# Moving the adaLN attention-gate accumulation for two column blocks from the Vector engine to GpSimd

A Trainium2 kernel in Tile, reviewed for correctness before it was run.

## The reference

~~~python
import math
import jax, jax.numpy as jnp
from jax import lax
import numpy as np
D_MODEL = 2048
BATCH = 1
SEQ = 256
DEPTH = 1
N_DIFF_HEADS = 8
DIFF_QK_DIM = 64
DIFF_V_DIM = 2 * DIFF_QK_DIM
N_DSA_HEADS = 8
DSA_HEAD_DIM = 128
N_IDX_HEADS = 16
IDX_DIM = 64
INDEX_TOPK = 256
D_FF = ((8 * D_MODEL // 3 + 255) // 256) * 256
ROPE_THETA = 500000.0
ROPE_FRACTION = 4
Q_BLOCK = 128
ADA_CHUNKS = 6
RMS_EPS = 1e-6
DIFF_Q = N_DIFF_HEADS * 2 * DIFF_QK_DIM
DIFF_K = N_DIFF_HEADS * 2 * DIFF_QK_DIM
DIFF_V = N_DIFF_HEADS * DIFF_V_DIM
DSA_Q = N_DSA_HEADS * DSA_HEAD_DIM
DSA_K = DSA_HEAD_DIM
DSA_V = DSA_HEAD_DIM
IDX_Q = N_IDX_HEADS * IDX_DIM
IDX_K = IDX_DIM
IDX_W = N_IDX_HEADS
PROJ_SIZES = (DIFF_Q, DIFF_K, DIFF_V, DSA_Q, DSA_K, DSA_V, IDX_Q, IDX_K, IDX_W)
PROJ_TOTAL = sum(PROJ_SIZES)
MIX_WIDTH = DIFF_V + N_DSA_HEADS * DSA_HEAD_DIM
kernel_name = "hybrid_diffattn_dsa_swiglu_adaln"
def rms_norm(x, g):
    xf = x.astype(jnp.float32)
    y = xf * lax.rsqrt(jnp.mean(xf * xf, axis=-1, keepdims=True) + RMS_EPS)
    return (y * g.astype(jnp.float32)).astype(x.dtype)
def rope_tables(positions, rot_dim):
    inv_freq = ROPE_THETA ** (-(jnp.arange(0, rot_dim, 2, dtype=jnp.float32) / rot_dim))
    ang = positions.astype(jnp.float32)[..., None] * inv_freq
    return jnp.cos(ang), jnp.sin(ang)
def partial_rope(x, positions):
    d = x.shape[-1]
    rot = d // ROPE_FRACTION
    cos, sin = rope_tables(positions, rot)
    cos, sin = cos[:, :, None, :], sin[:, :, None, :]
    xr = x[..., :rot].astype(jnp.float32)
    x1, x2 = xr[..., : rot // 2], xr[..., rot // 2:]
    rotated = jnp.concatenate([x1 * cos - x2 * sin, x2 * cos + x1 * sin], axis=-1)
    return jnp.concatenate([rotated.astype(x.dtype), x[..., rot:]], axis=-1)
def differential_attention(q1, q2, k1, k2, v, lam):
    B, S, H, dq = q1.shape
    scale = dq ** -0.5
    key_pos = jnp.arange(S)
    def block(i):
        start = i * Q_BLOCK
        qb1 = lax.dynamic_slice_in_dim(q1, start, Q_BLOCK, axis=1)
        qb2 = lax.dynamic_slice_in_dim(q2, start, Q_BLOCK, axis=1)
        q_pos = start + jnp.arange(Q_BLOCK)
        mask = key_pos[None, :] <= q_pos[:, None]
        s1 = jnp.einsum('bqhd,bkhd->bhqk', qb1, k1).astype(jnp.float32) * scale
        s2 = jnp.einsum('bqhd,bkhd->bhqk', qb2, k2).astype(jnp.float32) * scale
        p1 = jax.nn.softmax(jnp.where(mask, s1, -jnp.inf), axis=-1)
        p2 = jax.nn.softmax(jnp.where(mask, s2, -jnp.inf), axis=-1)
        attn = p1 - lam * p2
        return jnp.einsum('bhqk,bkhd->bqhd', attn.astype(v.dtype), v)
    out = lax.map(block, jnp.arange(S // Q_BLOCK))
    return out.transpose(1, 0, 2, 3, 4).reshape(B, S, H, v.shape[-1])
def indexed_sparse_attention(q, k, v, iq, ik, iw, k_top):
    B, S, H, D = q.shape
    scale = D ** -0.5
    key_pos = jnp.arange(S)
    def block(i):
        start = i * Q_BLOCK
        qb = lax.dynamic_slice_in_dim(q, start, Q_BLOCK, axis=1)
        iqb = lax.dynamic_slice_in_dim(iq, start, Q_BLOCK, axis=1)
        iwb = lax.dynamic_slice_in_dim(iw, start, Q_BLOCK, axis=1)
        q_pos = start + jnp.arange(Q_BLOCK)
        mask = key_pos[None, :] <= q_pos[:, None]
        logits = jnp.einsum('bqhd,bkd->bqhk', iqb, ik).astype(jnp.float32)
        score = jnp.einsum('bqhk,bqh->bqk', jax.nn.relu(logits), iwb.astype(jnp.float32))
        score = jnp.where(mask[None], score, -jnp.inf)
        _, sel = lax.top_k(score, k_top)
        valid = sel <= q_pos[None, :, None]
        k_sel = jax.vmap(lambda kb, ib: kb[ib])(k, sel)
        v_sel = jax.vmap(lambda vb, ib: vb[ib])(v, sel)
        s = jnp.einsum('bqhd,bqkd->bhqk', qb, k_sel).astype(jnp.float32) * scale
        s = jnp.where(valid[:, None], s, -jnp.inf)
        p = jax.nn.softmax(s, axis=-1)
        return jnp.einsum('bhqk,bqkd->bqhd', p.astype(v.dtype), v_sel)
    out = lax.map(block, jnp.arange(S // Q_BLOCK))
    return out.transpose(1, 0, 2, 3, 4).reshape(B, S, H, D)
def setup_inputs(seed: int = 0) -> dict:
    key = jax.random.key(seed)
    ks = jax.random.split(key, 20)
    f32 = jnp.float32
    def nrm(k, shape, scale):
        return jax.random.normal(k, shape, f32) * scale
    def gain(k, shape):
        return 1.0 + 0.05 * jax.random.normal(k, shape, f32)
    x = jax.random.normal(ks[0], (BATCH, SEQ, D_MODEL), f32)
    c = jax.random.normal(ks[1], (BATCH, D_MODEL), f32)
    offset = jax.random.randint(ks[2], (BATCH, 1), 0, 1024, dtype=jnp.int32)
    positions = (jnp.arange(SEQ, dtype=jnp.int32)[None, :] + offset).astype(jnp.int32)
    return {
        "x": x,
        "c": c,
        "positions": positions,
        "w_ada": nrm(ks[3], (DEPTH, D_MODEL, ADA_CHUNKS * D_MODEL), 0.5 * D_MODEL ** -0.5),
        "b_ada": nrm(ks[4], (DEPTH, ADA_CHUNKS * D_MODEL), 0.02),
        "g_attn_pre": gain(ks[5], (DEPTH, D_MODEL)),
        "g_attn_post": gain(ks[6], (DEPTH, D_MODEL)),
        "g_ffn_pre": gain(ks[7], (DEPTH, D_MODEL)),
        "g_ffn_post": gain(ks[8], (DEPTH, D_MODEL)),
        "w_in": nrm(ks[9], (DEPTH, D_MODEL, PROJ_TOTAL), D_MODEL ** -0.5),
        "lambda_q1": nrm(ks[10], (DEPTH, DIFF_QK_DIM), 0.1),
        "lambda_k1": nrm(ks[11], (DEPTH, DIFF_QK_DIM), 0.1),
        "lambda_q2": nrm(ks[12], (DEPTH, DIFF_QK_DIM), 0.1),
        "lambda_k2": nrm(ks[13], (DEPTH, DIFF_QK_DIM), 0.1),
        "g_diff_sub": gain(ks[14], (DEPTH, DIFF_V_DIM)),
        "w_o": nrm(ks[15], (DEPTH, MIX_WIDTH, D_MODEL), MIX_WIDTH ** -0.5),
        "w_gate": nrm(ks[16], (DEPTH, D_MODEL, D_FF), D_MODEL ** -0.5),
        "w_up": nrm(ks[17], (DEPTH, D_MODEL, D_FF), D_MODEL ** -0.5),
        "w_down": nrm(ks[18], (DEPTH, D_FF, D_MODEL), D_FF ** -0.5),
    }
def reference(x, c, positions, w_ada, b_ada, g_attn_pre, g_attn_post, g_ffn_pre,
              g_ffn_post, w_in, lambda_q1, lambda_k1, lambda_q2, lambda_k2,
              g_diff_sub, w_o, w_gate, w_up, w_down):
    B, S, _ = x.shape
    k_top = min(INDEX_TOPK, S // 4)
    offsets = [0]
    for sz in PROJ_SIZES:
        offsets.append(offsets[-1] + sz)
    idx_w_scale = (N_IDX_HEADS ** -0.5) * (IDX_DIM ** -0.5)
    for l in range(DEPTH):
        mod = jax.nn.silu(c) @ w_ada[l] + b_ada[l]
        shift_a, scale_a, gate_a, shift_f, scale_f, gate_f = jnp.split(mod, ADA_CHUNKS, axis=-1)
        h = rms_norm(x, g_attn_pre[l]) * (1.0 + scale_a[:, None]) + shift_a[:, None]
        proj = h @ w_in[l]
        parts = [proj[..., offsets[i]:offsets[i + 1]] for i in range(len(PROJ_SIZES))]
        d_q, d_k, d_v, s_q, s_k, s_v, i_q, i_k, i_w = parts
        d_q = d_q.reshape(B, S, N_DIFF_HEADS, 2, DIFF_QK_DIM)
        d_k = d_k.reshape(B, S, N_DIFF_HEADS, 2, DIFF_QK_DIM)
        q1 = partial_rope(d_q[..., 0, :], positions)
        q2 = partial_rope(d_q[..., 1, :], positions)
        k1 = partial_rope(d_k[..., 0, :], positions)
        k2 = partial_rope(d_k[..., 1, :], positions)
        d_v = d_v.reshape(B, S, N_DIFF_HEADS, DIFF_V_DIM)
        lam_init = 0.8 - 0.6 * math.exp(-0.3 * l)
        lam = (jnp.exp(jnp.sum(lambda_q1[l].astype(jnp.float32) * lambda_k1[l].astype(jnp.float32)))
               - jnp.exp(jnp.sum(lambda_q2[l].astype(jnp.float32) * lambda_k2[l].astype(jnp.float32)))
               + lam_init)
        diff_out = differential_attention(q1, q2, k1, k2, d_v, lam)
        diff_out = rms_norm(diff_out, g_diff_sub[l]) * (1.0 - lam_init)
        diff_out = diff_out.reshape(B, S, DIFF_V)
        s_q = partial_rope(s_q.reshape(B, S, N_DSA_HEADS, DSA_HEAD_DIM), positions)
        s_k = partial_rope(s_k.reshape(B, S, 1, DSA_HEAD_DIM), positions)[:, :, 0]
        i_q = partial_rope(i_q.reshape(B, S, N_IDX_HEADS, IDX_DIM), positions)
        i_k = partial_rope(i_k.reshape(B, S, 1, IDX_DIM), positions)[:, :, 0]
        i_w = i_w * idx_w_scale
        dsa_out = indexed_sparse_attention(s_q, s_k, s_v, i_q, i_k, i_w, k_top)
        dsa_out = dsa_out.reshape(B, S, N_DSA_HEADS * DSA_HEAD_DIM)
        mixed = jnp.concatenate([diff_out, dsa_out], axis=-1) @ w_o[l]
        x = x + gate_a[:, None] * rms_norm(mixed, g_attn_post[l])
        h = rms_norm(x, g_ffn_pre[l]) * (1.0 + scale_f[:, None]) + shift_f[:, None]
        ff = (jax.nn.silu(h @ w_gate[l]) * (h @ w_up[l])) @ w_down[l]
        x = x + gate_f[:, None] * rms_norm(ff, g_ffn_post[l])
    return x
_drawn_inputs = setup_inputs
def setup_inputs(seed=0):
    import zlib
    import numpy as np
    out = dict(_drawn_inputs(seed))
    spreads = {}
    factors = {'g_attn_post': 3.584,
     'g_ffn_pre': 2.887,
     'g_ffn_post': 3.92,
     'lambda_q1': 8.0,
     'lambda_q2': 2.864,
     'g_diff_sub': 4.143}
    for name, (base, spread) in spreads.items():
        noise = np.random.default_rng([zlib.crc32(name.encode()), seed]).standard_normal(out[name].shape)
        drawn = base * np.exp(spread * noise) if base else spread * noise
        out[name] = __import__('jax').numpy.asarray(drawn.astype(out[name].dtype))
    for name, factor in factors.items():
        out[name] = (out[name] * factor).astype(out[name].dtype)
    return out
~~~

## The kernel before

This version passed the check below.

~~~python
import math
from contextlib import ExitStack
import numpy as np
import concourse.bacc as _bacc
import concourse.bass as bass
import concourse.tile as tile
from concourse import mybir
from concourse.bass_utils import run_bass_kernel_spmd as _run
from concourse.masks import make_identity
from concourse._compat import with_exitstack
F32 = mybir.dt.float32
F32R = mybir.dt.float32r
I32 = mybir.dt.int32
BF16 = mybir.dt.bfloat16
AF = mybir.ActivationFunctionType
ALU = mybir.AluOpType
AX = mybir.AxisListType
PSUM = bass.MemoryType.PSUM
P = 128
S = 256
T = 2
D = 2048
KT = D // P
NPROJ = 5456
DFF = 5632
EPS = 1e-6
NEG = -(2.0 ** 100)
TOPK = min(256, S // 4)
C_DQ, C_DK, C_DV, C_SQ, C_SK, C_SV, C_IQ, C_IK, C_IW = (
    0, 1024, 2048, 3072, 4096, 4224, 4352, 5376, 5440)
LAM_INIT = 0.8 - 0.6 * math.exp(-0.3 * 0)
IDX_SCALE = (16 ** -0.5) * (64 ** -0.5)
INV_FREQ = [float(np.float32(500000.0 ** (-(2 * i) / 32.0))) for i in range(16)]
TWO_PI = 2.0 * math.pi
GROUPS = (1, 1, 2, 4, 8)
GA_DVE = (2, 3)
F_DVE = (2,)
A_DVE = ()
X_AT = (512, 1024, 2048)
PIN = True
RATE = (1, 1, 1, 2)
ATT = 1
FRATE = 2
RAW = 6
WB = 3
AHEAD = 3
GF_EVERY = 2
NSPLIT = 2
NCOLS = 113
CW1 = 6.28125
CW2 = 0.0019350051879882812
CW3 = TWO_PI - CW1 - CW2
class Packed:
    def __init__(self, flat):
        self.flat, self.at, self.loads = flat, 0, []
    def take(self, k0, nk, c0, n):
        a, self.at = self.at, self.at + P * nk * n
        self.loads.append((a, k0, nk, c0, n))
        return self.flat[a:self.at].rearrange("(p k n) -> p k n", k=nk, n=n)
    def lay_out(self, w):
        o = np.empty(w.size, w.dtype)
        assert self.at == w.size
        for a, k0, nk, c0, n in self.loads:
            v = w[k0 * P:(k0 + nk) * P, c0:c0 + n].reshape(nk, P, n)
            o[a:a + P * nk * n] = v.transpose(1, 0, 2).reshape(-1)
        return o
@with_exitstack
def layer(ctx, tc, x, vecs, positions, w_ada, b_ada, g_attn_post, g_ffn_post, w_in, lambda_q1,
          lambda_k1, lambda_q2, lambda_k2, w_o, w_gate, w_up, w_down, out):
    nc = tc.nc
    PE, DVE, ACT, POOL, SP = nc.tensor, nc.vector, nc.scalar, nc.gpsimd, nc.sync
    uid = [0]
    def nm(s):
        uid[0] += 1
        return f"{s}{uid[0]}"
    const = ctx.enter_context(tc.tile_pool(name="const", bufs=1))
    wp = ctx.enter_context(tc.tile_pool(name="wp", bufs=1))
    big = ctx.enter_context(tc.tile_pool(name="big", bufs=1))
    mmp = ctx.enter_context(tc.tile_pool(name="mmp", bufs=4, space=PSUM))
    trp = ctx.enter_context(tc.tile_pool(name="trp", bufs=3, space=PSUM))
    adp = ctx.enter_context(tc.tile_pool(name="adp", bufs=1, space=PSUM))
    def mm_bank():
        return mmp.tile([P, 512], F32, tag="mm", name=nm("mm"))
    def tr_bank():
        return trp.tile([P, 512], F32, tag="tr", name=nm("tr"))
    def ct(shape, name, dt=F32):
        return const.tile(shape, dt, tag=name, name=name)
    ident = ct([P, P], "ident")
    make_identity(nc, ident)
    ones = ct([P, P], "ones")
    POOL.memset(ones, 1.0)
    nhalf = ct([P, 8], "nhalf")
    POOL.memset(nhalf, -0.5)
    M = ct([P, 384], "mask")
    POOL.memset(M, 0.0)
    for c0 in (0, 256):
        POOL.affine_select(out=M[:, c0:c0 + P], in_=M[:, c0:c0 + P], pattern=[[-1, P]],
                           compare_op=ALU.is_ge, fill=NEG, base=0, channel_multiplier=1)
    warm = ct([P, 1], "warm")
    ACT.activation(warm, nhalf[:, 0:1], AF.Silu)
    sel = ct([P, 2], "sel")
    for i in range(2):
        DVE.tensor_reduce(sel[:, i:i + 1], ident[:, i::32], axis=AX.X, op=ALU.add)
    cols = ct([P, NCOLS], "cols")
    SP.dma_start(cols, vecs)
    pos_i = ct([P, T], "pos_i", I32)
    ACT.dma_start(pos_i, positions[0].rearrange("(t p) -> p t", p=P))
    class Halves:
        def __init__(self, name, nk):
            self.parts = [big.tile([P, nk, S], F32R, tag=f"big{i}", name=nm(name)) for i in range(2)]
        def __getitem__(self, at):
            return self.parts[at[1]][(at[0],) + at[2:]]
    xs = big.tile([P, T, D], F32, tag="big0", name="xs")
    xT = big.tile([P, KT, S], F32, tag="big1", name="xT")
    xd = x[0].rearrange("(t p) d -> p t d", p=P)
    for t in range(T):
        SP.dma_start(xs[:, t], xd[:, t])
    gA, bA, gF, bF = cols[:, 16:32], cols[:, 32:64], cols[:, 64:80], cols[:, 80:112]
    csil = ct([P, KT], "csil")
    ACT.activation(csil, cols[:, 0:16], AF.Silu)
    c33 = ct([P, KT, 33], "c33")
    POOL.memset(c33, 0.0)
    DVE.tensor_copy(c33[:, :, 1], csil)
    def rstd(o, ss, n, width, eng=DVE):
        t_ = const.tile([P, n], F32, tag=f"rs{n}", name=nm("rs"), bufs=2)
        eng.tensor_scalar(t_, ss, 1.0 / width, EPS, op0=ALU.mult, op1=ALU.add)
        POOL.tensor_tensor(o, t_, nhalf[:, :n], op=ALU.pow)
    def wload(rows, k0, nk, c0, n, more=None, pin=False):
        raw = wp.tile([P, 2048], F32, tag="raw", name=nm("raw"), bufs=RAW)
        rv = raw[:, :nk * n].rearrange("p (k n) -> p k n", n=n)
        SP.dma_start(rv, rows.take(k0, nk, c0, n))
        parts = {}
        for a in range(0, nk, 2):
            m = min(2, nk - a)
            step = min(n, 1024 // m)
            for b in range(0, n, step):
                w = min(step, n - b)
                if more is not None and a + m == nk:
                    hi = more.tile([P, 1024], F32R, tag="xhi", name=nm("xhi"))
                    lo = more.tile([P, 1024], F32R, tag="xlo", name=nm("xlo"))
                else:
                    hi = wp.tile([P, 1024], F32R, tag="whi", name=nm("whi"), bufs=WB)
                    lo = wp.tile([P, 1024], F32R, tag="wlo", name=nm("wlo"), bufs=WB)
                hv = hi[:, :m * w].rearrange("p (k n) -> p k n", n=w)
                lv = lo[:, :m * w].rearrange("p (k n) -> p k n", n=w)
                src = rv[:, a:a + m, b:b + w]
                made = [ACT.activation(hv, src, AF.Copy),
                        DVE.tensor_tensor(lv, src, hv.bitcast(F32), op=ALU.subtract)]
                if pin:
                    for i in made:
                        tc.keep_in_program_order(i)
                for i in range(m):
                    for q in range(0, w, 512):
                        e = min(q + 512, w)
                        parts[k0 + a + i, (b + q) // 512] = (hv[:, i, q:e], lv[:, i, q:e])
        return parts
    def mm3(ps, L, lk, t, whi, wlo, start, stop, pin=False):
        hi, lo = L[:, 0, lk, t * P:(t + 1) * P], L[:, 1, lk, t * P:(t + 1) * P]
        i = PE.matmul(ps, lhsT=hi, rhs=whi, start=start, stop=False)
        if pin:
            tc.keep_in_program_order(i)
        PE.matmul(ps, lhsT=hi, rhs=wlo, start=False, stop=False)
        PE.matmul(ps, lhsT=lo, rhs=whi, start=False, stop=stop)
    modA = ct([P, 2, KT], "modA")
    modF = ct([P, 2, KT], "modF")
    units, loaded, used, after = [], [0], [0], []
    def ada_block(col0s, n, on_pe, finish, brow=None):
        st = {}
        kk = 2048 // n
        nu = KT // kk
        nb = len(col0s)
        def new_acc(b):
            st["acc", b] = wp.tile([P, 512], F32, tag="aacc", name=nm("aacc"), bufs=2)
        def load(b, u):
            if u == 0 and brow is not None and (b == 0 or not on_pe):
                new_acc(b)
                if not on_pe:
                    POOL.memset(st["acc", b], 0.0)
                SP.dma_start(st["acc", b][0:1], brow)
            raw = wp.tile([P, 2048], F32, tag="raw", name=nm("raw"), bufs=RAW)
            st[b, u] = raw.rearrange("p (k n) -> p k n", n=n)
            SP.dma_start(st[b, u], w_ada.take(u * kk, kk, col0s[b], n))
        def use(b, u):
            if u == 0 and b == 0 and on_pe:
                st["ps"] = adp.tile([P, 512], F32, tag="ad", name=nm("ad"))
            if u == 0 and brow is None and not on_pe:
                new_acc(b)
            for i in range(kk):
                k = u * kk + i
                w = st[b, u][:, i, :]
                if on_pe:
                    j = k % 4
                    extra = brow is not None and j == 0
                    PE.matmul(st["ps"][32 * j:32 * j + 32, :n], lhsT=c33[:, k, 1 - b:33 - b], rhs=w,
                              start=(b == 0 and k < 4), stop=(b == nb - 1 and k >= 12 and not extra),
                              tile_position=(0, 32 * j))
                    continue
                acc = st["acc", b][:, :n]
                if k == 0 and brow is None:
                    DVE.tensor_scalar(acc, w, csil[:, 0:1], None, op0=ALU.mult)
                else:
                    DVE.scalar_tensor_tensor(acc, w, csil[:, k:k + 1], acc, op0=ALU.mult, op1=ALU.add)
            if u == nu - 1 and b == nb - 1:
                if on_pe:
                    if brow is None:
                        new_acc(0)
                    acc = st["acc", 0]
                    if brow is not None:
                        PE.matmul(st["ps"][0:32, :n], lhsT=ident[0:1, 0:32], rhs=acc[0:1, :n],
                                  start=False, stop=True, tile_position=(0, 0))
                    ACT.activation(acc[:, :n], st["ps"][:, :n], AF.Copy)
                    after.append(lambda: finish([acc]))
                else:
                    after.append(lambda: finish([st["acc", b] for b in range(nb)]))
        for b in range(nb):
            for u in range(nu):
                units.append((lambda b=b, u=u: load(b, u), lambda b=b, u=u: use(b, u)))
    def ada_loads():
        while loaded[0] < min(len(units), used[0] + AHEAD):
            units[loaded[0]][0]()
            loaded[0] += 1
    def ada_finish():
        while after:
            after.pop(0)()
    def ada_step(n=1):
        for _ in range(n):
            ada_finish()
            ada_loads()
            if used[0] < len(units):
                units[used[0]][1]()
                used[0] += 1
        ada_loads()
    def ada_until(n):
        if used[0] < n:
            ada_step(n - used[0])
        ada_finish()
    def ada_cols(dst, chunk, bcol, g, col, n, on_pe):
        m, k0 = n // P, col // P
        def finish(accs):
            ps = tr_bank()
            for i in range(m):
                if len(accs) == 1:
                    PE.matmul(ps[:, 2 * i:2 * i + 2], lhsT=accs[0][:, i * P:(i + 1) * P], rhs=sel,
                              start=True, stop=True)
                else:
                    for b in range(2):
                        PE.matmul(ps[:, 2 * i + b:2 * i + b + 1], lhsT=accs[b][:, i * P:(i + 1) * P],
                                  rhs=ones[:, 0:1], start=True, stop=True)
            d = dst[:, :, k0:k0 + m]
            DVE.tensor_tensor(d, ps[:, :2 * m].rearrange("p (m b) -> p b m", b=2),
                              bcol.rearrange("p (b k) -> p b k", b=2)[:, :, k0:k0 + m], op=ALU.add)
            DVE.scalar_tensor_tensor(d[:, 1], d[:, 1], 1.0, g[:, k0:k0 + m], op0=ALU.add, op1=ALU.mult)
        ada_block([chunk * D + col, (chunk + 1) * D + col], n, on_pe, finish)
    def ada_gate(G, chunk, col, on_pe):
        c0 = chunk * D + col
        def finish(accs):
            ps = tr_bank()
            PE.matmul(ps, lhsT=ones, rhs=accs[0], start=True, stop=True)
            DVE.tensor_tensor(G[:, col:col + 512], ps, G[:, col:col + 512], op=ALU.mult)
        ada_block([c0], 512, on_pe, finish, b_ada[0:1, c0:c0 + 512])
    ssx = ct([P, T], "ssx")
    rx = ct([P, T], "rx")
    for t in range(T):
        ACT.activation(xT[:, 8 * t:8 * t + 8], xs[:, t].rearrange("p (k q) -> p k q", q=S), AF.Square, accum_out=ssx[:, t:t + 1])
    rstd(rx, ssx, T, D)
    def x_tiles(k0):
        for t in range(T):
            xc = xs[:, t, k0 * P:(k0 + 4) * P]
            DVE.tensor_scalar(xc, xc, rx[:, t:t + 1], None, op0=ALU.mult)
            tr = tr_bank()
            for i in range(4):
                PE.transpose(tr[:, i * P:(i + 1) * P], xs[:, t, (k0 + i) * P:(k0 + i + 1) * P], ident)
            ACT.activation(xT[:, k0:k0 + 4, t * P:(t + 1) * P],
                           tr.rearrange("p (k q) -> p k q", k=4), AF.Copy)
    x_tiles(0)
    def make_h(H, src, mod, k, qs=slice(0, S), lk=None, on_act=True):
        lk = k if lk is None else lk
        n = qs.stop - qs.start
        hf = wp.tile([P, S], F32, tag="hf", name=nm("hf"), bufs=2)
        hi, lo = H[:, 0, lk, qs], H[:, 1, lk, qs]
        if on_act:
            ACT.activation(hf[:, :n], src, AF.Identity, bias=mod[:, 0, k:k + 1], scale=mod[:, 1, k:k + 1])
            ACT.activation(hi, hf[:, :n], AF.Copy)
        else:
            ACT.activation(hi, src, AF.Identity, bias=mod[:, 0, k:k + 1], scale=mod[:, 1, k:k + 1])
            DVE.tensor_scalar(hf[:, :n], src, mod[:, 1, k:k + 1], mod[:, 0, k:k + 1],
                              op0=ALU.mult, op1=ALU.add)
        DVE.tensor_tensor(lo, hf[:, :n], hi.bitcast(F32), op=ALU.subtract)
    ph1 = ExitStack()
    pp = ph1.enter_context(tc.tile_pool(name="pp", bufs=1))
    PR = pp.tile([P, T, NPROJ], F32, tag="PR", name="PR")
    Hs = {}
    def group_h(gi, k0, nk):
        if gi % 2:
            H = big.tile([P, 2, max(GROUPS[1::2]), S], F32R, tag="big0", name=nm("h"))
        else:
            H = pp.tile([P, 2, max(GROUPS[0::2]), S], F32R, tag="h0", name=nm("h"))
        for k in range(nk):
            make_h(H, xT[:, k0 + k, :], modA, k0 + k, lk=k)
        Hs[gi] = H
    lam_t = ct([P, 2], "lam_t")
    nlam = ct([P, 1], "nlam")
    def rope(t, c0, heads, d):
        rot = d // 4
        f = rot // 2
        n = heads * rot
        xv = PR[:, t, c0:c0 + heads * d].rearrange("p (h d) -> p h d", d=d)[:, :, :rot] \
            .rearrange("p h (s f) -> p h s f", s=2)
        cst, snt = (cs8, sn8) if f == 8 else (cs, sn)
        m1 = pp.tile([P, P], F32, tag="rp1", name=nm("rp1"), bufs=1)
        m2 = pp.tile([P, P], F32, tag="rp2", name=nm("rp2"), bufs=1)
        v1 = m1[:, :n].rearrange("p (h s f) -> p h s f", s=2, f=f)
        v2 = m2[:, :n].rearrange("p (h s f) -> p h s f", s=2, f=f)
        DVE.tensor_tensor(v1, xv, cst[:, t, None, None, :].to_broadcast([P, heads, 2, f]), op=ALU.mult)
        for s in range(2):
            DVE.tensor_tensor(v2[:, :, s, :], xv[:, :, 1 - s, :],
                               snt[:, t, s, None, :].to_broadcast([P, heads, f]), op=ALU.mult)
        DVE.tensor_tensor(xv, v1, v2, op=ALU.add)
    score = pp.tile([P, 384], F32, tag="score", name="score")
    nsel = pp.tile([P, 384], F32, tag="nsel", name="nsel")
    iwS = pp.tile([P, T, 16], F32, tag="iwS", name="iwS")
    ikT = pp.tile([P, S], F32, tag="ikT", name="ikT")
    skT = pp.tile([P, S], F32, tag="skT", name="skT")
    SEG = (slice(0, 128), slice(128, 384))
    acc_started = [False]
    def idx_keys():
        ik2 = pp.tile([P, T, 2, 64], F32, tag="on", name="ik2", bufs=2)
        tr = tr_bank()
        for t in range(T):
            src = PR[:, t, C_IK:C_IK + 64]
            DVE.tensor_copy(ik2[:, t], src[:, None, :].to_broadcast([P, 2, 64]))
            DVE.tensor_scalar(iwS[:, t], PR[:, t, C_IW:C_IW + 16], IDX_SCALE, None, op0=ALU.mult)
            PE.transpose(tr[:, t * P:(t + 1) * P], ik2[:, t].rearrange("p a b -> p (a b)"), ident)
        DVE.tensor_copy(ikT, tr[:, :S])
    def to_T(dst_cols):
        tr = tr_bank()
        for i, (t, c0) in enumerate(dst_cols):
            PE.transpose(tr[:, i * P:(i + 1) * P], PR[:, t, c0:c0 + P], ident)
        n = len(dst_cols) * P
        o = pp.tile([P, 512], F32, tag="qT", name=nm("qT"), bufs=2)
        ACT.activation(o[:, :n], tr[:, :n], AF.Copy)
        return o
    def idx_pairs(p0):
        st = {}
        def s0():
            st["q"] = to_T([(0, C_IQ + p0 * P), (1, C_IQ + p0 * P),
                            (0, C_IQ + (p0 + 1) * P), (1, C_IQ + (p0 + 1) * P)])
        def pair(j):
            sc = [tr_bank() for _ in range(2)]
            for t in range(T):
                for i in range(2):
                    r = slice(64 * i, 64 * i + 64)
                    PE.matmul(sc[i][:, SEG[t]], lhsT=st["q"][r, (2 * j + t) * P:(2 * j + t + 1) * P],
                              rhs=ikT[r, :P * (t + 1)], start=True, stop=True)
            for i in range(2):
                rl = pp.tile([P, 384], F32, tag="pT", name=nm("rl"), bufs=2)
                ACT.activation(rl, sc[i][:, :384], AF.Relu)
                h = 2 * (p0 + j) + i
                for t in range(T):
                    w = iwS[:, t, h:h + 1]
                    if not acc_started[0]:
                        DVE.tensor_scalar(score[:, SEG[t]], rl[:, SEG[t]], w, None, op0=ALU.mult)
                    else:
                        DVE.scalar_tensor_tensor(score[:, SEG[t]], rl[:, SEG[t]], w,
                                                 score[:, SEG[t]], op0=ALU.mult, op1=ALU.add)
                acc_started[0] = True
        return [s0, lambda: pair(0), lambda: pair(1)]
    jobs, newjobs, active = [], [], []
    def attn_step(admit=1):
        for _ in range(admit):
            if jobs:
                active.append(jobs.pop(0))
        for j in list(active):
            j.pop(0)()
            if not j:
                active.remove(j)
    def top_k():
        m8 = pp.tile([P, T, 8], F32, tag="m8", name="m8")
        def head():
            tr = tr_bank()
            for t in range(T):
                PE.transpose(tr[:, t * P:(t + 1) * P], PR[:, t, C_SK:C_SK + P], ident)
            DVE.tensor_copy(skT, tr[:, :S])
            DVE.tensor_tensor(score, score, M, op=ALU.add)
        def rounds(r0):
            for r in range(r0, r0 + 2):
                for t in range(T):
                    src = (score if r == 0 else nsel)[:, SEG[t]]
                    DVE.max(m8[:, t], src)
                    DVE.match_replace(nsel[:, SEG[t]], m8[:, t], src, NEG)
        def tail():
            DVE.tensor_tensor(nsel, nsel, score, op=ALU.is_equal)
            DVE.tensor_scalar(nsel, nsel, NEG, None, op0=ALU.mult)
        return [head] + [lambda r=r: rounds(r) for r in range(0, TOPK // 8, 2)] + [tail]
    mixT = [None]
    mixed = set()
    def scores(mms):
        sc = [tr_bank() for _ in range(2)]
        for t in range(T):
            for i in range(2):
                l, r = mms(i, t)
                PE.matmul(sc[i][:, SEG[t]], lhsT=l, rhs=r, start=True, stop=True)
        return sc
    def softmax_parts(sc, mask, scale):
        s = pp.tile([P, 2, 384], F32, tag="sc", name=nm("s"), bufs=2)
        mn = pp.tile([P, 2, T], F32, tag="mx", name=nm("mx"), bufs=2)
        l = pp.tile([P, 2, T], F32, tag="l", name=nm("l"), bufs=2)
        for i in range(2):
            for t in range(T):
                DVE.tensor_tensor_reduce(out=s[:, i, SEG[t]], in0=sc[i][:, SEG[t]], in1=mask[:, SEG[t]],
                                         scale=-scale, scalar=2.0 ** 120, op0=ALU.add, op1=ALU.min,
                                         accum_out=mn[:, i, t:t + 1])
            for t in range(T):
                ACT.activation(s[:, i, SEG[t]], s[:, i, SEG[t]], AF.Exp, scale=-1.0,
                               bias=mn[:, i, t:t + 1], accum_out=l[:, i, t:t + 1])
        return s, l
    def p_T(s2d):
        tr = tr_bank()
        for i in range(3):
            PE.transpose(tr[:, i * P:(i + 1) * P], s2d[:, i * P:(i + 1) * P], ident)
        o = pp.tile([P, 384], F32, tag="pT", name=nm("pT"), bufs=2)
        ACT.activation(o, tr[:, :384], AF.Copy)
        return o
    def dsa_pair(j):
        mt = mixT[0]
        c0 = C_SQ + 2 * j * P
        st = {}
        def s0():
            st["q"] = to_T([(0, c0), (1, c0), (0, c0 + P), (1, c0 + P)])
        def s1():
            qT = st["q"]
            sc = scores(lambda i, t: (qT[:, (2 * i + t) * P:(2 * i + t + 1) * P], skT[:, :P * (t + 1)]))
            st["s"], st["l"] = softmax_parts(sc, nsel, 128 ** -0.5)
        def s2():
            s, l = st["s"], st["l"]
            DVE.reciprocal(l, l)
            for i in range(2):
                for t in range(T):
                    ACT.activation(s[:, i, SEG[t]], s[:, i, SEG[t]], AF.Copy, scale=l[:, i, t:t + 1])
            st["p"] = [p_T(s[:, i]) for i in range(2)]
        def s3():
            o = tr_bank()
            v0, v1 = PR[:, 0, C_SV:C_SV + P], PR[:, 1, C_SV:C_SV + P]
            for i in range(2):
                pT, b = st["p"][i], 256 * i
                PE.matmul(o[:, b:b + P], lhsT=v0, rhs=pT[:, 0:128], start=True, stop=True)
                PE.matmul(o[:, b + P:b + 256], lhsT=v0, rhs=pT[:, 128:256], start=True, stop=False)
                PE.matmul(o[:, b + P:b + 256], lhsT=v1, rhs=pT[:, 256:384], start=False, stop=True)
            k = 8 + 2 * j
            ov = o.rearrange("p (k q) -> p k q", k=2)
            ACT.activation(mt[:, 0, k:k + 2, :], ov, AF.Copy)
            DVE.tensor_tensor(mt[:, 1, k:k + 2, :], ov, mt[:, 0, k:k + 2, :].bitcast(F32),
                              op=ALU.subtract)
            mixed.update((k, k + 1))
        return [s0, s1, s2, s3]
    def diff_head(h):
        mt = mixT[0]
        cq, ck, cv = C_DQ + h * P, C_DK + h * P, C_DV + h * P
        st = {}
        def s0():
            st["qk"] = to_T([(0, cq), (1, cq), (0, ck), (1, ck)])
        def s1():
            qk = st["qk"]
            sc = scores(lambda i, t: (qk[64 * i:64 * i + 64, t * P:(t + 1) * P],
                                      qk[64 * i:64 * i + 64, 256:256 + P * (t + 1)]))
            st["s"], st["l"] = softmax_parts(sc, M, 64 ** -0.5)
        def s2():
            s, l = st["s"], st["l"]
            rl = st["rl"] = pp.tile([P, 2, T], F32, tag="rcp", name=nm("rcp"), bufs=4)
            DVE.reciprocal(rl, l)
            w = pp.tile([P, T], F32, tag="w", name=nm("w"), bufs=2)
            DVE.scalar_tensor_tensor(w, l[:, 0, :], nlam, rl[:, 1, :], op0=ALU.mult, op1=ALU.mult)
            for t in range(T):
                DVE.scalar_tensor_tensor(s[:, 0, SEG[t]], s[:, 1, SEG[t]], w[:, t:t + 1],
                                         s[:, 0, SEG[t]], op0=ALU.mult, op1=ALU.add)
            st["a"] = p_T(s[:, 0])
        def s3():
            aT, rl = st["a"], st["rl"]
            v0, v1 = PR[:, 0, cv:cv + P], PR[:, 1, cv:cv + P]
            o = tr_bank()
            PE.matmul(o[:, 0:P], lhsT=aT[:, 0:128], rhs=v0, start=True, stop=True)
            PE.matmul(o[:, P:256], lhsT=aT[:, 128:256], rhs=v0, start=True, stop=False)
            PE.matmul(o[:, P:256], lhsT=aT[:, 256:384], rhs=v1, start=False, stop=True)
            on = st["on"] = pp.tile([P, T, P], F32, tag="on", name=nm("on"), bufs=2)
            ss = pp.tile([P, T], F32, tag="ss", name=nm("ss"), bufs=2)
            for t in range(T):
                ACT.activation(on[:, t], o[:, t * P:(t + 1) * P], AF.Square, scale=rl[:, 0, t:t + 1],
                               accum_out=ss[:, t:t + 1])
            rs = pp.tile([P, T], F32, tag="rsd", name=nm("rsd"), bufs=2)
            rstd(rs, ss, T, P)
            POOL.tensor_tensor(rs, rs, rl[:, 0, :], op=ALU.mult)
            for t in range(T):
                ACT.activation(on[:, t], o[:, t * P:(t + 1) * P], AF.Copy, scale=rs[:, t:t + 1])
        def s4():
            tr = tr_bank()
            for t in range(T):
                PE.transpose(tr[:, t * P:(t + 1) * P], st["on"][:, t], ident)
            ACT.activation(mt[:, 0, h, :], tr[:, :S], AF.Copy, scale=g08)
            DVE.scalar_tensor_tensor(mt[:, 1, h, :], tr[:, :S], g08, mt[:, 0, h, :].bitcast(F32),
                                     op0=ALU.mult, op1=ALU.subtract)
            mixed.add(h)
        return [s0, s1, s2, s3, s4]
    Ga = big.tile([P, D], F32, tag="Ga", name="Ga")
    def attend(ci):
        c0 = ci * 512
        for t in range(T):
            if ci == 10:
                rope(t, C_IQ + 12 * 64, 5, 64)
            elif ci == 9:
                rope(t, C_IQ + 4 * 64, 8, 64)
            elif ci == 8:
                rope(t, C_IQ, 4, 64)
                rope(t, C_SK, 1, 128)
            elif ci in (6, 7):
                rope(t, c0, 4, 128)
            elif ci < 4:
                rope(t, c0, 8, 64)
        if ci == 10:
            idx_keys()
            newjobs.append(idx_pairs(6))
        elif ci == 9:
            newjobs.extend([idx_pairs(2), idx_pairs(4)])
        elif ci == 8:
            newjobs.extend([idx_pairs(0), top_k()])
        elif ci in (6, 7):
            newjobs.extend([dsa_pair(2 * (ci - 6) + j) for j in range(2)])
        elif ci in (2, 3):
            newjobs.extend([diff_head(4 * (ci - 2) + j) for j in range(4)])
    g08 = ct([P, 1], "g08")
    DVE.tensor_scalar(g08, cols[:, 112:113], 1.0 - LAM_INIT, None, op0=ALU.mult)
    invf = ct([P, 16], "invf")
    for i in range(16):
        POOL.memset(invf[:, i:i + 1], INV_FREQ[i])
    posf = ct([P, T], "posf")
    DVE.tensor_copy(posf, pos_i)
    ang = ct([P, T, 16], "ang")
    for t in range(T):
        DVE.tensor_scalar(ang[:, t], invf, posf[:, t:t + 1], None, op0=ALU.mult)
    turn_i = ct([P, T, 16], "turn_i", I32)
    turn = ct([P, T, 16], "turn")
    DVE.tensor_scalar(turn, ang, 1.0 / TWO_PI, None, op0=ALU.mult)
    DVE.tensor_copy(turn_i, turn)
    DVE.tensor_copy(turn, turn_i)
    for cw in (CW1, CW2, CW3):
        DVE.scalar_tensor_tensor(ang, turn, -cw, ang, op0=ALU.mult, op1=ALU.add)
    for sgn in (1.0, -1.0):
        DVE.tensor_scalar(turn, ang, sgn * math.pi, sgn * -TWO_PI,
                          op0=ALU.is_gt if sgn > 0 else ALU.is_lt, op1=ALU.mult)
        DVE.tensor_tensor(ang, ang, turn, op=ALU.add)
    DVE.tensor_scalar(ang, ang, 3.1415925, -3.1415925, op0=ALU.min, op1=ALU.max)
    sn = ct([P, T, 2, 16], "sn")
    cs = ct([P, T, 16], "cs")
    ACT.activation(sn[:, :, 1, :], ang, AF.Sin)
    ACT.activation(cs, ang, AF.Sin, scale=0.5)
    DVE.tensor_scalar(sn[:, :, 0, :], sn[:, :, 1, :], -1.0, None, op0=ALU.mult)
    DVE.tensor_tensor(cs, cs, cs, op=ALU.mult)
    DVE.tensor_scalar(cs, cs, -2.0, 1.0, op0=ALU.mult, op1=ALU.add)
    sn8 = ct([P, T, 2, 8], "sn8")
    cs8 = ct([P, T, 8], "cs8")
    DVE.tensor_copy(sn8.rearrange("p t s f -> p (t s) f"),
                    sn.rearrange("p t s f -> p (t s) f")[:, :, ::2])
    DVE.tensor_copy(cs8, cs[:, :, ::2])
    sizes = GROUPS
    need, k0 = [], 0
    for gi, nk in enumerate(sizes):
        k = k0
        while k < k0 + nk:
            w = next(w for w in (4, 2, 1) if w <= k0 + nk - k)
            ada_cols(modA, 0, bA, gA, k * P, w * P, k not in A_DVE)
            k += w
        need.append(len(units))
        k0 += nk
    order = (0, 2, 4, 10, 9, 8, 1, 3, 5, 6, 7)
    while used[0] < need[0]:
        units[used[0]][0]()
        units[used[0]][1]()
        used[0] += 1
    loaded[0] = used[0]
    ada_finish()
    group_h(0, 0, sizes[0])
    for b in range(4):
        ada_gate(Ga, 2, b * 512, b not in GA_DVE)
    need_ga = len(units)
    for b in range(4):
        ada_cols(modF, 3, bF, gF, b * 512, 512, b not in F_DVE)
        if b == 1:
            need_f1 = len(units)
    need_f2 = len(units)
    k0 = 0
    for gi, nk in enumerate(sizes):
        first, last = gi == 0, gi == len(sizes) - 1
        if last:
            mixT[0] = Halves("mixT", KT)
            tc.keep_in_program_order(SP.dma_start(Ga, g_attn_post[0].partition_broadcast(P)))
        if gi == 2:
            lamv = wp.tile([P, 4, 64], F32, tag="hf", name="lamv", bufs=2)
            for i, lv in enumerate((lambda_q1, lambda_k1, lambda_q2, lambda_k2)):
                tc.keep_in_program_order(SP.dma_start(lamv[:, i, :], lv[0].partition_broadcast(P)))
        if gi == 3:
            for i in range(2):
                DVE.tensor_tensor(lamv[:, 2 * i], lamv[:, 2 * i], lamv[:, 2 * i + 1], op=ALU.mult)
                DVE.tensor_reduce(lam_t[:, i:i + 1], lamv[:, 2 * i], axis=AX.X, op=ALU.add)
            ACT.activation(lam_t, lam_t, AF.Exp)
            DVE.scalar_tensor_tensor(nlam, lam_t[:, 1:2], -LAM_INIT, lam_t[:, 0:1],
                                     op0=ALU.add, op1=ALU.subtract)
        W = {1: 2048, 2: 1024}.get(nk, 512)
        spans = [(c, min(W, NPROJ - c)) for c in range(0, NPROJ, W)]
        if last:
            spans = [(512 * ci, min(512, NPROJ - 512 * ci)) for ci in order]
        blocks = [(si, a) for si in range(len(spans)) for a in range(k0, k0 + nk, 4)]
        ns = len(blocks)
        banks = {}
        for bi, (si, a) in enumerate(blocks):
            s0, sw = spans[si]
            tl = wload(w_in, a, min(4, k0 + nk - a), s0, sw, pin=first and bi == 0 and PIN)
            for b in range(0, sw, 512):
                c0, n = s0 + b, min(512, sw - b)
                if a == k0:
                    banks[c0] = [mm_bank() for _ in range(T)]
                for k in range(a, min(a + 4, k0 + nk)):
                    whi, wlo = tl[k, b // 512]
                    for t in range(T):
                        mm3(banks[c0][t][:, :n], Hs[gi], k - k0, t, whi, wlo, k == k0, k == k0 + nk - 1)
                if a + 4 < k0 + nk:
                    continue
                if first and c0 in X_AT:
                    x_tiles(4 + 4 * X_AT.index(c0))
                for t in range(T):
                    dst = PR[:, t, c0:c0 + n]
                    if first:
                        ACT.activation(dst, banks[c0][t][:, :n], AF.Copy)
                    else:
                        DVE.tensor_tensor(dst, banks[c0][t][:, :n], dst, op=ALU.add)
                if last:
                    attend(c0 // 512)
            if last:
                ada_step(RATE[bi % len(RATE)])
                for _ in range(ATT):
                    attn_step()
                jobs.extend(newjobs)
                newjobs.clear()
            else:
                lo_, hi_ = need[gi], need[gi + 1]
                goal = lo_ + -(-(hi_ - lo_) * (bi + 1) // max(1, ns - 2))
                if used[0] < min(goal, hi_):
                    ada_step(min(goal, hi_) - used[0])
                elif bi == ns - 2:
                    ada_until(hi_)
                    group_h(gi + 1, k0 + nk, sizes[gi + 1])
        k0 += nk
    mt = mixT[0]
    ssy = ct([P, T, 4], "ssy")
    ry = ct([P, T], "ry")
    def post(bank, t, ci, G, ss, dst, prev=None, stay=False):
        cs_ = slice(ci * 512, ci * 512 + 512)
        src = bank
        if prev is not None:
            DVE.tensor_tensor(dst[:, t, cs_], bank, dst[:, t, cs_], op=ALU.add)
            src = dst[:, t, cs_]
        j = tr_bank()
        ACT.activation(j, src, AF.Square, accum_out=ss[:, t, ci:ci + 1])
        DVE.tensor_tensor(bank if stay else dst[:, t, cs_], src, G[:, cs_], op=ALU.mult)
    def tail_pair(rows, L, kbase, nk, cs, banks, side, done):
        blocks = [(a, ci) for a in range(0, nk - 4, 4) for ci in cs]
        for a, ci in blocks:
            for (k, _), (whi, wlo) in wload(rows, kbase + a, 4, ci * 512, 512).items():
                for t in range(T):
                    mm3(banks[ci, t], *L(k - kbase), t, whi, wlo, k == kbase, False)
            side()
        tl = {ci: wload(rows, kbase + nk - 4, 4, ci * 512, 512, ph2 if ci == cs[1] else None)
              for ci in cs}
        for t in range(T):
            for ci in cs:
                for (k, _), (whi, wlo) in tl[ci].items():
                    mm3(banks[ci, t], *L(k - kbase), t, whi, wlo, k == kbase, k == kbase + nk - 1,
                        pin=True)
            done[0](t)
        for t in range(T):
            done[1](t)
    def side():
        ada_step(1)
        for _ in range(ATT):
            attn_step()
    def need_mix(ks):
        while not mixed.issuperset(ks):
            attn_step()
    banks = {(ci, t): mm_bank() for ci in (0, 1) for t in range(T)}
    for a in (0, 4, 8, 12):
        need_mix(range(a, a + 4))
        for ci in (0, 1):
            for (k, _), (whi, wlo) in wload(w_o, a, 4, ci * 512, 512).items():
                for t in range(T):
                    mm3(banks[ci, t], mt, k, t, whi, wlo, k == 0, k == KT - 1)
            side()
    while jobs or active:
        attn_step()
    ph1.close()
    ph2 = ctx.enter_context(tc.tile_pool(name="ph2", bufs=1))
    x1 = ph2.tile([P, T, D], F32, tag="x1", name="x1")
    for t in range(T):
        tc.keep_in_program_order(SP.dma_start(x1[:, t], xd[:, t]))
    y = ph2.tile([P, T, D], F32, tag="y", name="y")
    ada_until(need_ga)
    for ci in (0, 1):
        for t in range(T):
            post(banks[ci, t], t, ci, Ga, ssy, y)
    H2 = ph2.tile([P, 2, KT, S], F32R, tag="h2", name="h2")
    sst = ct([P, T], "sst")
    ss1 = ct([P, T, 2], "ss1")
    sss = ct([P, T], "sss")
    r1 = ct([P, T], "r1")
    dg = [ph2.tile([P, P], F32, tag=f"dg{t}", name=f"dg{t}") for t in range(T)]
    def h2_tiles(t, k0, k1):
        for k in range(k0, k1, 4):
            tr = tr_bank()
            for i in range(4):
                PE.matmul(tr[:, i * P:(i + 1) * P], lhsT=x1[:, t, (k + i) * P:(k + i + 1) * P],
                          rhs=dg[t], start=True, stop=True)
            for i in range(4):
                make_h(H2, tr[:, i * P:(i + 1) * P], modF, k + i, slice(t * P, (t + 1) * P),
                       on_act=i % 2 == 1)
    def residual(t):
        for ci in (2, 3):
            post(banks[ci, t], t, ci, Ga, ssy, y)
        DVE.tensor_reduce(sst[:, t:t + 1], ssy[:, t], axis=AX.X, op=ALU.add)
        rstd(ry[:, t:t + 1], sst[:, t:t + 1], 1, D)
        for h in range(2):
            hs = slice(1024 * h, 1024 * h + 1024)
            DVE.scalar_tensor_tensor(x1[:, t, hs], y[:, t, hs], ry[:, t:t + 1], x1[:, t, hs],
                                     op0=ALU.mult, op1=ALU.add)
            ACT.activation(y[:, t, hs], x1[:, t, hs], AF.Square, accum_out=ss1[:, t, h:h + 1])
        POOL.tensor_tensor(sss[:, t:t + 1], ss1[:, t, 0:1], ss1[:, t, 1:2], op=ALU.add)
        rstd(r1[:, t:t + 1], sss[:, t:t + 1], 1, D, POOL)
        POOL.tensor_scalar(dg[t], ident, r1[:, t:t + 1], None, op0=ALU.mult)
    def first_half(t):
        if t == 0:
            ada_until(need_f1)
        h2_tiles(t, 0, 8)
    banks = {(ci, t): mm_bank() for ci in (2, 3) for t in range(T)}
    tail_pair(w_o, lambda k: (mt, k), 0, KT, (2, 3), banks, side, (residual, first_half))
    Gf = big.tile([P, D], F32, tag="Ga", name="Gf")
    tc.keep_in_program_order(SP.dma_start(Gf, g_ffn_post[0].partition_broadcast(P)))
    ssf = ct([P, T, 4], "ssf")
    NG = (4, 4, 3)
    fc = 0
    for gi, ng in enumerate(NG):
        gT = Halves("gT", 16)
        def gslot(k):
            return gT, k
        parts = {}
        if gi == 0:
            part = [ph2.tile([P, 8, 512], F32, tag="y", name="part"),
                    ph2.tile([P, 8, 512], F32, tag="part", name="part2") if NSPLIT > 2 else None]
            for lc in range(NSPLIT):
                for wi, w in enumerate((w_gate, w_up)):
                    banks = [mm_bank() for _ in range(T)]
                    for a in range(0, 8, 4):
                        tl = wload(w, a, 4, lc * 512, 512)
                        for t in range(T):
                            for (k, _), (whi, wlo) in tl.items():
                                mm3(banks[t], H2, k, t, whi, wlo, k == 0, k == 7)
                        if used[0] < need_f2:
                            ada_step(min(FRATE, need_f2 - used[0]))
                    for t in range(T):
                        pt = parts[lc, wi, t] = part[lc // 2][:, 4 * (lc % 2) + 2 * wi + t, :]
                        ACT.activation(pt, banks[t], AF.Copy)
            ada_until(need_f2)
            for t in range(T):
                h2_tiles(t, 8, 16)
            for b in range(4):
                ada_gate(Gf, 5, b * 512, False)
        for lc in range(ng):
            c0 = fc * 512
            sil = []
            for wi, w in enumerate((w_gate, w_up)):
                banks = [mm_bank() for _ in range(T)]
                first = 8 if (lc, wi, 0) in parts else 0
                for a in range(first, KT, 4):
                    for (k, _), (whi, wlo) in wload(w, a, 4, c0, 512).items():
                        for t in range(T):
                            mm3(banks[t], H2, k, t, whi, wlo, k == first, k == KT - 1)
                    if (lc > 0 or gi) and (a // 4) % GF_EVERY == 0:
                        ada_step()
                for t in range(T):
                    src = banks[t]
                    if first:
                        src = parts[lc, wi, t]
                        DVE.tensor_tensor(src, banks[t], src, op=ALU.add)
                    if wi == 0:
                        s_ = ph2.tile([P, 512], F32, tag="sil", name=nm("sil"), bufs=3)
                        ACT.activation(s_, src, AF.Silu)
                        sil.append(s_)
                    else:
                        DVE.tensor_tensor(sil[t], src, sil[t], op=ALU.mult)
                        tr = tr_bank()
                        for i in range(4):
                            PE.transpose(tr[:, i * P:(i + 1) * P], sil[t][:, i * P:(i + 1) * P], ident)
                        g, k = gslot(4 * lc)
                        qs = slice(t * P, (t + 1) * P)
                        tv = tr.rearrange("p (k q) -> p k q", k=4)
                        ACT.activation(g[:, 0, k:k + 4, qs], tv, AF.Copy)
                        DVE.tensor_tensor(g[:, 1, k:k + 4, qs], tv,
                                          g[:, 0, k:k + 4, qs].bitcast(F32), op=ALU.subtract)
            fc += 1
        if gi == 0:
            ff = ph2.tile([P, T, D], F32, tag="y", name="ff")
        def partial(bank, t, ci):
            dst = ff[:, t, ci * 512:ci * 512 + 512]
            if gi == 0:
                ACT.activation(dst, bank, AF.Copy)
            else:
                DVE.tensor_tensor(dst, bank, dst, op=ALU.add)
        kbase = (fc - ng) * 4
        nk = ng * 4
        last = gi == len(NG) - 1
        for ci in range(2 if last else 4):
            banks = [mm_bank() for _ in range(T)]
            for a in range(0, nk, 4):
                for (k, _), (whi, wlo) in wload(w_down, kbase + a, 4, ci * 512, 512).items():
                    g, gk = gslot(k - kbase)
                    for t in range(T):
                        mm3(banks[t], g, gk, t, whi, wlo, k == kbase, k == kbase + nk - 1)
            for t in range(T):
                if not last:
                    partial(banks[t], t, ci)
                else:
                    post(banks[t], t, ci, Gf, ssf, ff, prev=True)
    od = out[0].rearrange("(t p) d -> p t d", p=P)
    def out_block(t, ci):
        cs_ = slice(ci * 512, ci * 512 + 512)
        DVE.scalar_tensor_tensor(ff[:, t, cs_], banks[ci, t] if ci > 1 else ff[:, t, cs_], ry[:, t:t + 1],
                                 x1[:, t, cs_], op0=ALU.mult, op1=ALU.add)
        SP.dma_start(od[:, t, cs_], ff[:, t, cs_])
    def finish_out(t):
        for ci in (2, 3):
            post(banks[ci, t], t, ci, Gf, ssf, ff, prev=True, stay=True)
            if t:
                out_block(0, ci)
        DVE.tensor_reduce(sst[:, t:t + 1], ssf[:, t], axis=AX.X, op=ALU.add)
        rstd(ry[:, t:t + 1], sst[:, t:t + 1], 1, D)
        for ci in range(4 if t else 2):
            out_block(t, ci)
    banks = {(ci, t): mm_bank() for ci in (2, 3) for t in range(T)}
    tail_pair(w_down, gslot, kbase, nk, (2, 3), banks, lambda: None, (finish_out, lambda t: None))
NAMES = ("x", "vecs", "positions", "w_ada", "b_ada", "g_attn_post", "g_ffn_post", "w_in",
         "lambda_q1", "lambda_k1", "lambda_q2", "lambda_k2", "w_o", "w_gate", "w_up", "w_down")
PACKED = ("w_ada", "w_in", "w_o", "w_gate", "w_up", "w_down")
def kernel(**inputs):
    b = inputs["b_ada"][0]
    rows = [inputs["c"][0], inputs["g_attn_pre"][0], b[:4096], inputs["g_ffn_pre"][0], b[6144:10240],
            inputs["g_diff_sub"][0]]
    inputs["vecs"] = np.concatenate([np.asarray(r) for r in rows]).reshape(NCOLS, P).T
    arrays = {n: np.ascontiguousarray(inputs[n]) for n in NAMES}
    nc = _bacc.Bacc("TRN2", target_bir_lowering=False, num_devices=1)
    args = {}
    for n, a in arrays.items():
        shape = (a.size,) if n in PACKED else a.shape
        ap = nc.dram_tensor(f"in_{n}_dram", shape, mybir.dt.from_np(a.dtype), kind="ExternalInput").ap()
        args[n] = Packed(ap) if n in PACKED else ap
    o = nc.dram_tensor("out_0_dram", (1, S, D), F32, kind="ExternalOutput").ap()
    with tile.TileContext(nc, schedule_with_timeline_sim=True) as tc:
        layer(tc, *args.values(), o)
    for n in PACKED:
        arrays[n] = args[n].lay_out(arrays[n][0])
    r = _run(nc, [{f"in_{n}_dram": a for n, a in arrays.items()}], core_ids=[0])
    return r.results[0]["out_0_dram"]
~~~

## The change

Two of the four 512-column blocks of the attention gate (`GA_DVE = (2, 3)`) are computed off the TensorEngine, as a running sum of `w_ada` rows scaled by silu(c). The change gives `ada_block` and `ada_gate` an engine argument `V` and passes `POOL` for the blocks in `GA_POOL`. Those multiply-adds then run on GpSimd while the Vector engine is busy with weight splitting and attention. All other ada blocks keep the Vector engine as `V`, `ada_cols` and the `Gf` gates through the default.

~~~diff
--- before.py
+++ after.py
@@ -33,8 +33,9 @@
 INV_FREQ = [float(np.float32(500000.0 ** (-(2 * i) / 32.0))) for i in range(16)]
 TWO_PI = 2.0 * math.pi
 GROUPS = (1, 1, 2, 4, 8)
 GA_DVE = (2, 3)
+GA_POOL = (2, 3)
 F_DVE = (2,)
 A_DVE = ()
 X_AT = (512, 1024, 2048)
 PIN = True
@@ -163,9 +164,9 @@
         PE.matmul(ps, lhsT=lo, rhs=whi, start=False, stop=stop)
     modA = ct([P, 2, KT], "modA")
     modF = ct([P, 2, KT], "modF")
     units, loaded, used, after = [], [0], [0], []
-    def ada_block(col0s, n, on_pe, finish, brow=None):
+    def ada_block(col0s, n, on_pe, finish, brow=None, V=DVE):
         st = {}
         kk = 2048 // n
         nu = KT // kk
         nb = len(col0s)
@@ -196,11 +197,11 @@
                               tile_position=(0, 32 * j))
                     continue
                 acc = st["acc", b][:, :n]
                 if k == 0 and brow is None:
-                    DVE.tensor_scalar(acc, w, csil[:, 0:1], None, op0=ALU.mult)
+                    V.tensor_scalar(acc, w, csil[:, 0:1], None, op0=ALU.mult)
                 else:
-                    DVE.scalar_tensor_tensor(acc, w, csil[:, k:k + 1], acc, op0=ALU.mult, op1=ALU.add)
+                    V.scalar_tensor_tensor(acc, w, csil[:, k:k + 1], acc, op0=ALU.mult, op1=ALU.add)
             if u == nu - 1 and b == nb - 1:
                 if on_pe:
                     if brow is None:
                         new_acc(0)
@@ -250,15 +251,15 @@
             DVE.tensor_tensor(d, ps[:, :2 * m].rearrange("p (m b) -> p b m", b=2),
                               bcol.rearrange("p (b k) -> p b k", b=2)[:, :, k0:k0 + m], op=ALU.add)
             DVE.scalar_tensor_tensor(d[:, 1], d[:, 1], 1.0, g[:, k0:k0 + m], op0=ALU.add, op1=ALU.mult)
         ada_block([chunk * D + col, (chunk + 1) * D + col], n, on_pe, finish)
-    def ada_gate(G, chunk, col, on_pe):
+    def ada_gate(G, chunk, col, on_pe, V=DVE):
         c0 = chunk * D + col
         def finish(accs):
             ps = tr_bank()
             PE.matmul(ps, lhsT=ones, rhs=accs[0], start=True, stop=True)
             DVE.tensor_tensor(G[:, col:col + 512], ps, G[:, col:col + 512], op=ALU.mult)
-        ada_block([c0], 512, on_pe, finish, b_ada[0:1, c0:c0 + 512])
+        ada_block([c0], 512, on_pe, finish, b_ada[0:1, c0:c0 + 512], V)
     ssx = ct([P, T], "ssx")
     rx = ct([P, T], "rx")
     for t in range(T):
         ACT.activation(xT[:, 8 * t:8 * t + 8], xs[:, t].rearrange("p (k q) -> p k q", q=S), AF.Square, accum_out=ssx[:, t:t + 1])
@@ -578,9 +579,9 @@
     loaded[0] = used[0]
     ada_finish()
     group_h(0, 0, sizes[0])
     for b in range(4):
-        ada_gate(Ga, 2, b * 512, b not in GA_DVE)
+        ada_gate(Ga, 2, b * 512, b not in GA_DVE, POOL if b in GA_POOL else DVE)
     need_ga = len(units)
     for b in range(4):
         ada_cols(modF, 3, bF, gF, b * 512, 512, b not in F_DVE)
         if b == 1:
~~~

## The check

The check is the build for the chip, then a run in the instruction-level simulator with its race detector on. The run must end, and the outputs must be finite and agree with the reference within bounds. The ways it can end:

A. it passes
B. a data race: two accesses to the same memory (SBUF, PSUM or DRAM) that nothing orders, a PSUM bank conflict among them
C. a semaphore race: a wait that different increments can meet, or an increment or clear that is not ordered with a wait and can change what the wait sees
D. deadlock or hang: instructions wait on each other for ever, whether the build finds the cycle, the simulator stops, or the run times out
E. NaN or inf turns up in an output or on the way
F. wrong values: finite, but they differ from the reference by more than the check allows
G. a read of memory that was never written or still holds another tile's data, or an access out of bounds
H. the build refuses the kernel: no space, an operand or instruction that the hardware rules do not allow, or a check of the builder such as low-precision accumulation
I. the chip stops the program with an error

## The review, before the run

**What actually moves.** `GA_POOL` equals `GA_DVE`, so blocks 2 and 3 have `on_pe` False and `V=POOL`. Each block has `kk = 2048 // 512 = 4` and `nu = 4`. That makes 16 calls of `V.scalar_tensor_tensor(acc, w, csil[:, k:k + 1], acc, op0=ALU.mult, op1=ALU.add)` per block, 32 in all. `brow` is given, so the `V.tensor_scalar` branch is never taken on POOL.

**Argument plumbing: safe.** `ada_block([c0], 512, on_pe, finish, b_ada[...], V)` matches `finish, brow=None, V=DVE` by position. `V` is a parameter of each call, so the closures in `units` bind it correctly. `ada_cols` and the `Gf` gates fall back to DVE.

**acc (`aacc`, 2 slots): safe.** The order is `POOL.memset`, then the DMA of `brow` into row 0, then 16 POOL updates, then a PE read in `finish`. Tile derives each of these edges from the accesses, including memset→DMA→POOL. Every update touches the same partitions at the same offsets, so no Q7 core reads what another core wrote.

Allocation order is unchanged. Block 3's acc is created after block 2's unit 1, by which time block 1's `finish` has been issued, because `ada_finish` runs at the head of each `ada_step`.

**raw (6 slots): safe.** GpSimd holds each slot longer, but at most `AHEAD = 3` ada units are loaded ahead, and the consumer waits on nothing that needs a later raw tile. Slower release costs time and adds no cycle.

**POOL queue against attention: safe.** `rstd` and `rs * rl` in `diff_head` also run on POOL and may wait behind these updates. By data the updates depend on the memset of acc, DMA, `csil` and the previous update, none of which reads an attention result. No pinned instruction was added to POOL.

**Initialisation and numerics: safe.** The memset covers all of acc, the bias is in row 0 only, and `ones` sums over partitions once. The operands stay fp32 and the additions keep their order. The in-place form `out = in1 = acc` is the same as on DVE.

**Memory space: safe.** acc, raw and `csil` are all SBUF, all 128 partitions, starting at partition 0. The Trainium skill's GPSIMD reference forbids PSUM operands to this engine. The PSUM product in `finish` remains on DVE.

**Least trusted: the instruction itself on that engine.** The previous version proves the following on POOL:
- `memset` and `affine_select`
- `tensor_tensor`, with `pow`, `mult` and `add`
- `tensor_scalar`, with immediates in `rstd(..., POOL)` and with a per-partition pointer in `POOL.tensor_scalar(dg[t], ident, r1[:, t:t + 1], ...)`

It never issues `scalar_tensor_tensor` there; every earlier use is on DVE. This form takes two tensor streams plus a pointer scalar with two ALU ops, and neither proven form covers that combination.

The skill's GPSIMD reference describes Pool instructions as entries in a software dispatch table and names `tensor_tensor`, `iota`, `memset` and `tensor_copy`. It gives no support for the fused form. A Python method on the engine object would not establish that the opcode is legal on Pool for trn2. The build for the chip checks that, and it is the one suspicion no line of code closes. If the build accepts the instruction, everything else points to a pass.

A safe rewrite would use the two proven forms: `POOL.tensor_scalar` into a scratch tile, then `POOL.tensor_tensor` add.

Chances: A 0.37, B 0.01, C 0.01, D 0.03, E 0.01, F 0.02, G 0.01, H 0.53, I 0.01.
Forecast: H

## The result

The version was refused by the build.

~~~text
ValueError: I-2027: Engine Pool is invalid for TensorScalarPtr instruction. Must be DVE. A scalar_tensor_tensor runs only on the Vector engine (DVE), and the compiler refuses the program. Use nc.vector.scalar_tensor_tensor
  line 638, in layer: ada_step(RATE[bi % len(RATE)])
  line 231, in ada_step: units[used[0]][1]()
  line 218, in <lambda>: units.append((lambda b=b, u=u: load(b, u), lambda b=b, u=u: use(b, u)))
  line 203, in use: V.scalar_tensor_tensor(acc, w, csil[:, k:k + 1], acc, op0=ALU.mult, op1=ALU.add)
~~~

## The repair

A later version passed the same check. Against the failing version:

~~~diff
--- before.py
+++ after.py
@@ -197,7 +197,10 @@
                               tile_position=(0, 32 * j))
                     continue
                 acc = st["acc", b][:, :n]
-                if k == 0 and brow is None:
+                if V is POOL:
+                    POOL.tensor_scalar(w, w, csil[:, k:k + 1], None, op0=ALU.mult)
+                    POOL.tensor_tensor(acc, acc, w, op=ALU.add)
+                elif k == 0 and brow is None:
                     V.tensor_scalar(acc, w, csil[:, 0:1], None, op0=ALU.mult)
                 else:
                     V.scalar_tensor_tensor(acc, w, csil[:, k:k + 1], acc, op0=ALU.mult, op1=ALU.add)
~~~

## Why

The fault is one instruction on an engine that cannot run it. `ada_gate(Ga, 2, b * 512, b not in GA_DVE, POOL if b in GA_POOL else DVE)` passes `POOL` for `b` = 2 and 3. `ada_block` receives it as `V`. In `use`, the changed line `V.scalar_tensor_tensor(acc, w, csil[:, k:k + 1], acc, op0=ALU.mult, op1=ALU.add)` then becomes a GpSimd instruction.

Both blocks are given `brow`, so the test `k == 0 and brow is None` is never true for them. Every one of their updates, `k = 0` included, takes the `scalar_tensor_tensor` branch.

The first such call can be counted out. The Ga units are queued after the modA units; by the time the last group begins all the modA units and no Ga unit have been used (`ada_until(hi_)`, with goals capped at `hi_`). Blocks 0 and 1 run on the TensorEngine and take four units each, so block 2 starts with the ninth Ga unit.

`ada_step(RATE[bi % len(RATE)])` with `RATE = (1, 1, 1, 2)` uses 8 units over `bi` = 0 to 6. The ninth therefore falls at `bi = 7`, as the first of that step's two. The traceback runs through this `ada_step` call, the queued lambda and `use`. The builder raises while `layer` is still issuing instructions, before any scheduling or simulation, so no order of events between engines is involved.

The message calls the instruction `TensorScalarPtr`, says the engine "Must be DVE", and says that a `scalar_tensor_tensor` runs only on DVE. This is not a ban on pointer scalars on GpSimd. The earlier version passed with `POOL.tensor_scalar(dg[t], ident, r1[:, t:t + 1], None, op0=ALU.mult)`, which has a `[P, 1]` pointer operand on that engine.

The repair adds `if V is POOL:` and splits the fused step in two. `POOL.tensor_scalar(w, w, csil[:, k:k + 1], None, op0=ALU.mult)` scales the weight slice in place. `POOL.tensor_tensor(acc, acc, w, op=ALU.add)` adds it to the running sum. Both forms were already used on GpSimd in the passing version.

Overwriting `w` is harmless, because `w` is slice `i` of the raw tile of that unit and, for these blocks, nothing reads it after the add. The accumulation over `k` keeps its order.

This is a cure and does not merely quiet the check. The illegal instruction is no longer issued, and the work stays on GpSimd as the change set out. The two lines in the POOL branch do the work. Turning the old `if` into `elif` only keeps the old branches for DVE blocks, where `V` is now always `DVE`.

The evidence does not settle whether the split rounds exactly as the fused form did. It shows only that the later version passed the check. It also does not show whether moving the work to GpSimd gains any time.

## On a chip

No program reached a chip, because the build refuses the kernel. The tool message says a `scalar_tensor_tensor` runs only on the Vector engine; nothing shown tells what a chip would do if such an instruction were forced onto GpSimd.

## The review in hindsight

The forecast, H, was right. The deciding step was to compare the operations the passing version already issues on `POOL` with the one the change adds: "It never issues `scalar_tensor_tensor` there; every earlier use is on DVE." That separated the fused form from `tensor_scalar` with a pointer and from `tensor_tensor`, both already accepted there.

The review also saw that the `V.tensor_scalar` branch is never reached for these blocks, so every POOL update had to be the untested form. The rewrite it named has the same two steps as the repair; the repair writes the product in place over `w`, where the review proposed a scratch tile.

It left 0.37 on a pass. That was fair, since no line of the code and no skill page states that the fused form is confined to DVE.

## What to carry to other kernels

When a change swaps the engine object under an existing call, list every instruction form that the new engine will issue and look for each one in code known to build on that engine. An engine object that offers the method does not prove that the engine runs the instruction: here the refusal came from the builder at the call. On GpSimd, `tensor_scalar` with a pointer operand followed by `tensor_tensor` passed where the fused `scalar_tensor_tensor` was refused.
